# A change to a kernel

A Trainium2 kernel in raw Bass. Each change is traced through the code before it is run; then its result is given, and at the end why.

## The inputs

From the reference program:

~~~python
D_MODEL = 1024
BATCH = 1
SEQ = 256
DEPTH = 1
DEC_BATCH = 8
DEC_SEQ = 4
PAST_LEN = 256
PAGE_SIZE = 128
HEAD_DIM = 64
N_MIXERS = 4
MIX_W = D_MODEL
GROUP_W = MIX_W // N_MIXERS
H_A = GROUP_W // HEAD_DIM
H_B = GROUP_W // HEAD_DIM
H_C = GROUP_W // HEAD_DIM
H_D = GROUP_W // HEAD_DIM
LORA_W = 64
LORA_A = 64
LORA_G = 128
A_PROJ = 3 * GROUP_W + LORA_W + LORA_A + LORA_G
B_PROJ = 3 * GROUP_W + H_B
C_PROJ = 2 * GROUP_W
D_PROJ = 3 * GROUP_W
IN_W = A_PROJ + B_PROJ + C_PROJ + D_PROJ
IN_SPLITS = (A_PROJ, A_PROJ + B_PROJ, A_PROJ + B_PROJ + C_PROJ)
CHUNK = 128
Q_BLOCK = 128
DIL_PATTERNS = ((128, 1), (512, 4), (2048, 16))
DIL_MAX_WINDOW = 2048
N_MEM = 256
CA_HEADS = 4
CA_HEAD_DIM = D_MODEL // CA_HEADS
CA_W = CA_HEADS * CA_HEAD_DIM
PEER_HEADS = 8
PEER_DK = 256
N_KEYS = 128
N_EXPERTS = N_KEYS * N_KEYS
PEER_TOPK = 16
PEER_BLOCK = 128
FORGET_BIAS = 3.0
NORM_EPS = 1e-6
GN_EPS = 64e-5
NEG_INF = -1e30
kernel_name = "hybrid_rwkv7_fox_sgu_dilated_peer_step"
~~~

The reference program's inputs, by name, type and shape:

~~~text
x_prompt: float32 [1, 256, 1024]
x_sample: float32 [8, 4, 1024]
mem_prompt: float32 [1, 256, 1024]
state_a_wkv: float32 [1, 8, 4, 64, 64]
state_a_shift: float32 [1, 8, 1024]
cache_b_k: float32 [1, 20, 128, 4, 64]
cache_b_v: float32 [1, 20, 128, 4, 64]
cache_b_logf: float32 [1, 20, 128, 4]
cache_d_k: float32 [1, 8, 256, 4, 64]
cache_d_v: float32 [1, 8, 256, 4, 64]
cache_mem_k: float32 [1, 8, 256, 4, 256]
cache_mem_v: float32 [1, 8, 256, 4, 256]
page_table: int32 [8, 2]
norm_g: float32 [1, 3, 1024]
w_in: float32 [1, 1024, 3076]
b_f: float32 [1, 4]
a_mu: float32 [1, 1024]
a_w0: float32 [1, 256]
a_w2: float32 [1, 64, 256]
a_a0: float32 [1, 256]
a_a2: float32 [1, 64, 256]
a_g2: float32 [1, 128, 256]
a_kk: float32 [1, 256]
a_ka: float32 [1, 256]
a_rk: float32 [1, 4, 64]
a_lnw: float32 [1, 256]
a_lnb: float32 [1, 256]
c_lng: float32 [1, 256]
c_lnb: float32 [1, 256]
c_ws: float32 [1, 4, 128, 128]
c_bs: float32 [1, 4, 128]
out_g: float32 [1, 1024]
w_out: float32 [1, 1024, 1024]
ca_mem_g: float32 [1, 1024]
ca_wq: float32 [1, 1024, 1024]
ca_wk: float32 [1, 1024, 1024]
ca_wv: float32 [1, 1024, 1024]
ca_wo: float32 [1, 1024, 1024]
peer_wq: float32 [1, 1024, 2048]
peer_keys: float32 [1, 8, 2, 128, 128]
peer_u: float32 [1, 16384, 1024]
peer_v: float32 [1, 16384, 1024]
final_g: float32 [1024]
~~~

## The kernel

This version passes the check below. Parts that the changes do not touch are left out, as marked.

~~~python
from contextlib import ExitStack
import concourse.bass as bass
import numpy as np
from concourse import mybir
ALU = mybir.AluOpType
ACT = mybir.ActivationFunctionType
F32 = mybir.dt.float32
I32 = mybir.dt.int32
U32 = mybir.dt.uint32
X = mybir.AxisListType.X
P = 128
D = 1024
KC = D // P
T = 256
B, Q = 8, 4
TS = B * Q
N = T + TS
TILES = [(0, P), (P, P), (T, TS)]
HD = 64
# ... lines 20 to 23 left out
CH = 32
HEADS, TOPK, NK = 8, 16, 128
NEG = -1e30
EPS, GN_EPS = 1e-6, 64e-5
DIL = ((128, 1), (512, 4), (2048, 16))
def blocks(name, form, who, columns):
    return [(name, 256 * i, 256, form, who) for i in columns]
BLOCKS = (
    blocks("w_in", "F", "all", range(6))
    + [("w_in", 1536, 260, "T", "all"), ("w_in", 1796, 256, "F", "all"), ("w_in", 2052, 256, "T", "all"),
       ("w_in", 2308, 256, "F", "all"), ("w_in", 2564, 256, "F", "all"), ("w_in", 2820, 256, "T", "all")]
    + blocks("ca_wk", "F", "mem", range(4)) + blocks("ca_wv", "T", "mem", range(4))
    + blocks("w_out", "T", "A", range(4)) + blocks("w_out", "T", "B", range(4))
# ... lines 37 to 44 stand in the diff
RING = 3
GAP = 3
NIT = 18
SLOTS = NIT * 16
DGS = 4
WCOLS = 260
BQ, BK, CU, DQ, DK = 8, 10, 12, 14, 16
TBV, TLF, TCV, TDV, TW = 0, 256, 260, 516, 772
COLS_OF = {"all": (0, N), "A": (P, N), "B": (0, P), "mem": (0, MEM)}
# ... lines 54 to 58 left out
    for b, (name, c0, n, form, who) in enumerate(BLOCKS):
# ... lines 60 to 74 left out
def constants():
    i = np.arange(P)
    r, c = i[:, None], i[None, :]
    cols = {}
    cols["ident"] = (r == c) * 1.0
    cols["eps"] = np.tile([EPS, GN_EPS] * 8, (P, 1))
# ... lines 81 to 104 left out
    cols["lf_new_l"] = np.tile((nb[:, None] == mb[None]) & (nt[:, None] <= mt[None]), (4, 1)) * 1.0
    rhs = np.ones((TS, PAST + TS))
    rhs[:, PAST:] = nt[:, None] > nt[None]
    cols["lf_new_r"] = np.tile(rhs, (4, 1))
# ... lines 109 to 112 left out
        mult = sum(((off >= 0) & (off <= w) & (off % d == 0)) * 1.0 for w, d in DIL)
# ... lines 114 to 121 left out
    cols["iota16"] = np.tile(np.arange(16.0), (P, 1))
    cols["prow"] = i[:, None] * 1.0
    cols["groupsum"] = (r % TS == np.arange(TS)[None]) * 1.0
    where, at = {}, 0
    for k, v in cols.items():
        where[k] = (at, v.shape[1])
# ... lines 128 to 134 left out
    place, before, held, landings = [], [], {}, []
# ... lines 136 to 143 left out
PLACE, BEFORE, LANDINGS = ring_places()
# ... lines 145 to 151 left out
class Steps:
# ... lines 153 to 155 left out
    def sem(self, name):
        if name not in self.sems:
            self.sems[name] = self.new(name)
            self.order.setdefault(name, [])
        return self.sems[name]
    def inc(self, name, step=None):
        s = self.sem(name)
        self.order[name].append(step)
        return s, 1
    def at(self, name, step):
        s = self.sem(name)
        order = self.known.get(name)
        return s, 1 if order is None else order.index(step) + 1
    def now(self, name):
        return self.sem(name), len(self.order[name])
def sbuf_map(nc):
    m = {}
    at = [(nc.sbuf_base + 63) // 64 * 64]
    places = {}
    def put(name, *shape, dt=F32, rows=P):
        size = int(np.prod(shape)) * 4
        places[name] = at[0]
        m[name] = nc.alloc_sbuf_tensor_at(name, [rows, *shape], dt, offset=at[0])
        at[0] += (size + 63) // 64 * 64
        return m[name]
# ... lines 181 to 191 left out
    base = at[0]
# ... lines 193 to 196 left out
    at[0] = base
    put("hT", 18, N)
    put("hTok", 3, TW)
    at[0] = max(at[0], norms_end)
# ... lines 201 to 234 left out
    end, at[0] = at[0], mix
# ... lines 236 to 252 left out
    at[0] = max(at[0], end)
    at[0] = base
# ... lines 255 to 269 left out
    at[0] = peer
# ... lines 271 to 278 left out
    put("ts", 2, TOPK)
    put("ti", 2, TOPK, dt=U32)
    put("tif", 2, TOPK)
    put("bj", 2, TOPK, dt=U32)
    put("bji", 2, TOPK, dt=U32)
    put("bjf", 2, TOPK)
    put("ef", 2, TOPK)
    put("idx3", 3, TOPK, dt=U32)
    for name in ("bs", "ge", "gn", "act", "gl", "wv"):
        put(name, 2, TOPK)
    put("gs", 16)
    assert at[0] <= nc.sbuf_usable_end, at[0]
    at[0] = places["xT"]
    put("far", FAR, 2 * D)
    assert at[0] <= places["stat"], at[0]
    at[0] = places["YT"]
    put("qPa", KC, N)
    at[0] = places["const"] + 4 * CONST_AT["m_ab"][0]
    put("qPb", KC, N)
    assert at[0] <= places["const"] + 4 * CONST_AT["iota16"][0]
    return m
def build(nc, io, steps_known=None):
    ctx = ExitStack()
    with ctx:
        S = Steps(lambda n: ctx.enter_context(nc.semaphore(n)), steps_known)
        M = sbuf_map(nc)
        PS = ctx.enter_context(nc.psum_tensor("ps", [P, 8, 512], F32))
# ... lines 306 to 308 left out
def program(nc, io, S, M, PS, block):
    inc, at, now = S.inc, S.at, S.now
    def cst(name, rows=P, cols=None):
        a, n = CONST_AT[name]
        return M["const"][0:rows, a:a + (cols or n)]
# ... lines 314 to 319 left out
    xT, W, YT, stat, stage = M["xT"], M["W"], M["YT"], M["stat"], M["stage"]
# ... lines 321 to 328 left out
    ORDER = (
        [("lin", 0), ("mem_stat", None), ("lin", 1), ("lin", 2), ("mem_turn", None), ("lin", 3), ("rw_pre", None), ("rw_kk", None), ("rw_vec", None), ("rw_tile", 0), ("rw_tile", 1),
         ("lf_input", None), ("rw_scan", None), ("lf", None), ("decays", None), ("rw_tile", 2), ("rw_sample", None),
         ("rw_out", None), ("fill", 11), ("gsum", 0), ("attn", None), ("sgu_gate", None), ("gscale", (0, GA)),
         ("gscale", (0, GB)), ("sattn_soft", None), ("sgu_norm", None), ("sattn", None), ("sgu", 0), ("gsum", 1),
         ("sgu", 1), ("gsum", 3), ("sgu", 2), ("fill", 19), ("gsum", 2), ("gscale", (1, GA)), ("gscale", (3, GA)),
         ("gscale", (2, GA))]
        + [("lin", OUT_A), ("gscale", (1, GB)), ("lin", OUT_A + 1), ("gscale", (3, GB)), ("lin", OUT_A + 2), ("gscale", (2, GB))]
        + [("lin", OUT_A + 3), ("stat", (0, 1)), ("lin", OUT_B), ("part", 0), ("lin", OUT_B + 1)]
        + [("stat", (0, 2)), ("lin", OUT_B + 2), ("lin", OUT_B + 3), ("norm", (0, (1, 2))), ("stat", (0, 0))]
        + [("lin", Q_A + i) for i in range(4)] + [("norm", (0, (0,)))] + [("lin", Q_B + i) for i in range(4)]
# ... lines 340 to 347 stand in the diff
    keys, SA, dg = (M[k] for k in ("keys", "SA", "dg"))
    def row(n):
        s = PLACE[n]
        return M["near"][:, s, :] if s < NEAR else M["far"][:, s - NEAR, :]
# ... lines 352 to 358 stand in the diff
    CUNITS = [(h, qb) for qb in (1, 0) for h in range(4)]
    PART = hX[:].rearrange("p k n -> p (k n)")[:, 0:D]
    GN_BANK = (6, 7, 5, 4)
    SQUARES = [M["OS"][:].rearrange("p a b -> p (a b)")[:, 0:2 * N].rearrange("p (j n) -> p j n", j=2)] \
        + [M["SQ"][:, 2 * (g % 2):2 * (g % 2) + 2, :] for g in (1, 2, 3)]
# ... lines 364 to 397 left out
    def rows_of(kind, t):
        return TILES[t][1] if kind == "x" else P
    def follow(stages):
        for name, argument in ORDER:
            if name in stages:
# ... lines 403 to 410 stand in the diff
        sp.dma_start(M["pt"][:], io["page_table"].to_broadcast([P, B * 2])).then_inc(S.sem("pt_in"), 16)
        def load_block(b):
            name, c0, n = BLOCKS[b][0:3]
            if b >= RING:
                sp.wait_ge(S.sem("pe_lin"), LAST[b - RING])
            sp.dma_start(W[:, b % RING, 0:KC * n], io[name][D * c0:D * (c0 + n)].rearrange("(p x) -> p x", p=P))\
                .then_inc(S.sem(f"w{b % RING}_in"), 16)
        load_block(0)
        for t in range(2):
            sp.dma_start(M["xm"][:, t, :], io["mem_prompt"][t * P:(t + 1) * P, :]).then_inc(S.sem(f"xm{t}_in"), 16)
# ... lines 421 to 428 left out
        for a, n, name in ((0, GW, "c_lng"), (GW, GW, "c_lnb"), (2 * GW, 4, "b_f")):
            sp.dma_start(M["rows"][:, a:a + n], io[name].to_broadcast([P, n])).then_inc(S.sem("rows_in"), 16)
# ... lines 431 to 465 left out
        for t, (t0, m) in enumerate(TILES):
            sp.dma_start(X1[0:m, t, :], io["x_all"][t0:t0 + m, :]).then_inc(S.sem("X1_in"), 16)
        for r in range(3):
            sp.dma_start(gr[:, r, :], io["gains"][r:r + 1, :].to_broadcast([P, D])).then_inc(S.sem("gr_in"), 16)
# ... lines 470 to 473 left out
        for i, b in enumerate((0, 2, 4, 6, 1, 3, 5, 7)):
            load_block(Q_A + i)
            sp.dma_start(MR[:, b, :], io["mk_s"][b]).then_inc(S.sem(f"mr{b}_in"), 16)
        for b in (0, 2, 1, 3, 4, 6, 5, 7):
            sp.wait_ge(*at("pe_mr", ("k", b % 2)))
            sp.dma_start(MR[:, b, :], io["mv_s"][b]).then_inc(S.sem(f"mr{b}_in"), 16)
# ... lines 480 to 486 left out
        for g in range(4):
            sp.dma_start(gr[32 * g:32 * g + 32, 0, :], XN[0:TS, 2, :]).then_inc(S.sem("xs_in"), 16)
        for b in range(O_C + 2, len(BLOCKS)):
            load_block(b)
        for t in ROUND:
            t0, m = TILES[t]
            sp.wait_ge(*at("dve_fin", ("y", t)))
            sp.dma_start(io["o_y"][t0:t0 + m, :], X1[0:m, t, :]).then_inc(S.sem("out_sp"), 16)
        sp.wait_ge(S.sem("out_sp"), 16 * (n_out + 8))
    @block.tensor
    def _(pe):
        mm, tr = nc.tensor.matmul, nc.tensor.transpose
        npose, filled = [0], [KC * LAST[3]]
        def transposes(kind, t, src, m, done):
            for half in range(2):
# ... lines 502 to 506 left out
                ins.then_inc(*inc(done, npose[0]))
# ... lines 508 to 515 left out
        def product(u, k):
            b, cc, nn, t = UNITS[u]
            src = x_of_block(b)
            if k == 0:
                if u == LAST[b - 1] or u == 0:
                    pe.wait_ge(S.sem(f"w{b % RING}_in"), 16 * (b // RING + 1))
# ... lines 522 to 527 left out
            if t is None:
                lo, hi = COLS_OF[BLOCKS[b][4]]
# ... lines 530 to 572 left out
        def headsum(src, bank, step):
            for c in range(2):
                ins = mm(PS[:, bank + c, 0:N], cst("headsum"), src[:, c, :], start=True, stop=True)
            ins.then_inc(*inc("pe_rw", step))
# ... lines 577 to 586 left out
        def rw_tile(t):
# ... lines 588 to 620 left out
            def four(bank, lhs, rhs, step):
                for i in range(4):
                    ins = mm(PS[0:m, bank, i * m:(i + 1) * m], lhs(i), rhs(i), start=True, stop=True)
                ins.then_inc(*inc("pe_rw", (step, t)))
# ... lines 625 to 683 left out
            for cc in range(4):
                bank = (2, 3, 6, 7)[cc]
                rows = slice(CH * cc, CH * cc + CH)
# ... lines 687 to 752 left out
        def attn():
            for s in range(NA + 3):
# ... lines 755 to 781 left out
                if s >= 3:
# ... lines 783 to 785 left out
                    if u == 0:
                        pe.wait_ge(*at("act_gn", ("rms", 0)))
# ... lines 788 to 805 left out
        def sattn():
            for g, (kc, vc) in enumerate(((BK, TBV), (DK, TDV))):
# ... lines 808 to 819 left out
                for odd, c in ((0, 0), (0, 1), (1, 0), (1, 1)):
                    for j in range(4):
                        b, rows = 2 * j + odd, slice(32 * j, 32 * j + 32)
# ... lines 823 to 825 left out
                    for j in range(4):
                        b, rows = 2 * j + odd, slice(32 * j, 32 * j + 32)
# ... lines 828 to 839 left out
            for g, vc in enumerate((TBV, TDV)):
# ... lines 841 to 843 left out
                for j in range(2):
                    for kt in range(3):
                        for q in range(4):
                            b, rows = 4 * j + q, slice(32 * q, 32 * q + 32)
# ... lines 848 to 859 left out
        def gsum(g):
            pe.wait_ge(*at("act_gn", ("sq", g)))
# ... lines 862 to 869 left out
        def norm(argument):
            i, tiles = argument
            for t in tiles:
                m = TILES[t][1]
                pe.wait_ge(*at("dve_nx", (i, t)))
                for half in range(2):
# ... lines 876 to 879 left out
                    ins.then_inc(*inc("pe_nx", (i, t, half)))
            pe.wait_ge(*at("act_nx", (i, tiles[-1], 1)))
# ... lines 882 to 918 left out
        def scross_k():
            pe.wait_ge(*at("pool_cx", "q"))
            pe.wait_ge(*at("act_lin", ("unit", LAST[Q_B + 3])))
            for odd in range(2):
                for j in range(4):
                    pe.wait_ge(S.sem(f"mr{2 * j + odd}_in"), 16)
                for c in range(KC):
                    for j in range(4):
                        b, rows = 2 * j + odd, slice(32 * j, 32 * j + 32)
# ... lines 928 to 930 left out
        def scross_v():
# ... lines 932 to 937 left out
            for j in range(2):
                for b in range(4 * j, 4 * j + 4):
                    pe.wait_ge(S.sem(f"mr{b}_in"), 16 * 2)
                for half, kt in ((0, 0), (0, 1), (1, 0), (1, 1)):
                    for q in range(4):
                        b, rows, a = 4 * j + q, slice(32 * q, 32 * q + 32), kt * D + half * 512
# ... lines 944 to 955 left out
        def residual(t):
            m = TILES[t][1]
            for half in range(2):
                mm(PS[0:m, 2 + 2 * t + half, :], ident[0:m, 0:m], X1[0:m, t, half * 512:(half + 1) * 512],
                   start=True, stop=False, skip_group_check=True)
        def score(argument):
            h, who = argument
            if h == 0 and who == "A":
                pe.wait_ge(S.sem("keys_in"), 16)
            elif who == "A":
                pe.wait_ge(*at("act_s", ("A", h - 1)))
# ... lines 967 to 973 stand in the diff
                    if t < 2:
                        ps, a = PS[:, 6, :], (2 * (1 - t) + c) * NK
                    else:
                        ps, a = PS[32 * (h // 2):32 * (h // 2) + 32, 7, :], c * NK
                    ins = mm(ps[:, a:a + NK], qP(2 * h + c)[:, t0:t0 + m], keys[:, 2 * h + c, :], start=True, stop=True,
                             skip_group_check=t == 2)
            ins.then_inc(*inc("pe_s", (who, h)))
        def rounds(it):
# ... lines 982 to 997 stand in the diff
                    product(LAST[blocks[0] - 1] + x // KC, x % KC)
            if it < 5:
                score((3 + it, "A"))
            for b in work(it)[:] if it >= 5 else ():
                score((b - H_B, "B"))
        pe.wait_ge(*at("dve_xT", 5))
        STAGES = {
            "lin": linear, "mem_turn": lambda: turn(3, 5), "fill": fill, "rw_pre": rw_pre, "rw_kk": rw_kk,
# ... lines 1006 to 1010 left out
    def _(act):
        A = nc.scalar.activation
        act.wait_ge(S.sem("const0_in"), 16)
        def norm_stat(first, end):
            for i in range(first, end):
                kind, t = NORMS0[i]
                m = rows_of(kind, t)
                act.wait_ge(S.sem(f"{kind}{t}_in"), 16)
                if i >= 2:
                    act.wait_ge(*at("act_sq", i - 2))
                A(YT[0:m].rearrange("p a b -> p (a b)")[:, i % 2 * D:(i % 2 + 1) * D],
                  M[kind][0:m, t, :], ACT.Square, accum_out=stat[0:m, i:i + 1]).then_inc(*inc("act_sq", i))
                act.wait_ge(*at("act_sq", i))
                A(stat[0:m, 8 + i:9 + i], stat[0:m, i:i + 1], ACT.Sqrt, scale=1.0 / D,
                  bias=cst("eps", m, 1)).then_inc(*inc("act_rms", i))
# ... lines 1026 to 1037 left out
        def evacuate_units(first, end):
            for u in range(first, end):
# ... lines 1040 to 1042 left out
                lo, hi = COLS_OF[BLOCKS[b][4]]
                act.wait_ge(*at("pe_lin", ("unit", u + 1)))
                src, scale = PS[:, u % 2, 0:hi - lo], 1.0
                if name == "w_in" and t is None:
                    j = c0 // P if c0 < 1536 else (c0 - 1796) // P + CU if c0 < 2052 else (c0 - 2308) // P + DQ
                    dst = hT[:, j, :]
                    scale = HD ** -0.5 if j in (BQ, BQ + 1, DQ, DQ + 1) else 1.0
                elif name == "ca_wq":
                    dst, scale = hX[:, c0 // P, lo:hi], 256 ** -0.5
# ... lines 1052 to 1068 left out
        def rw_pre():
# ... lines 1070 to 1074 left out
            for step, name, bank, dst in (("sigw", "w0", 2, lw), ("siga", "a0", 4, aa)):
# ... lines 1076 to 1078 left out
                ins.then_inc(*inc("act_rw", step))
            act.wait_ge(*at("pe_rw", "lora_g"))
            A(gg[:], PS[:, 6:8, 0:N], ACT.Copy).then_inc(*inc("act_rw", "g"))
        def rw_kk():
            catch_up("kksq")
            act.wait_ge(*at("dve_rw", "kkm"))
            A(t2, t2, ACT.Sqrt).then_inc(*inc("act_rw", "kkr"))
            act.wait_ge(*at("dve_rw", "Gx"))
            A(Pi, Gc, ACT.Exp, scale=-1.0).then_inc(*inc("act_rw", "Pi"))
# ... lines 1088 to 1090 left out
        def rw_tile(t):
            m = TILES[t][1]
            def take(dst, bank, step):
                act.wait_ge(*at("pe_rw", (step, t)))
                A(quad(dst, m), PS[0:m, bank, 0:4 * m].rearrange("p (a b) -> p a b", a=4), ACT.Copy)\
                    .then_inc(*inc("act_rw", (step, t)))
# ... lines 1097 to 1126 left out
            A(U0n[0:m], PS[0:m, 7, 0:GW], ACT.Copy, scale=-1.0).then_inc(*inc("act_rw", ("u0n", t)))
# ... lines 1128 to 1134 left out
        def rw_out():
# ... lines 1136 to 1138 left out
            A(t1[:], Y0[:], ACT.Square).then_inc(*inc("act_rw", "ysq"))
            catch_up("ysq")
            act.wait_ge(*at("pe_rw", "var"))
            A(t2, PS[:, 2:4, 0:N], ACT.Sqrt, scale=1.0 / HD, bias=cst("eps")[:, 1:2]).then_inc(*inc("act_rw", "yrs"))
            catch_up("var")
        def lf_input():
            act.wait_ge(*at("dve_lf", "x"))
            for step, src, dst, kw in (("abs", 0, 12, {}), ("exp", 12, 12, {"scale": -1.0}), ("ln", 12, 12, {"bias": 1.0})):
                f = {"abs": ACT.Abs, "exp": ACT.Exp, "ln": ACT.Ln}[step]
                A(soft[:, dst:dst + 12], soft[:, src:src + 12], f, **kw).then_inc(*inc("act_lf", step))
                act.wait_ge(*now("act_lf"))
        def attn():
            for s in range(NA + 2):
                if s < NA:
                    w = P * (AUNITS[s][5] + 1)
                    act.wait_ge(*at("dve_at", ("sc", s)))
                    A(SC[:, s % 3, 0:w], SC[:, s % 3, 0:w], ACT.Exp, bias=soft[:, 24 + s % 2:25 + s % 2],
                      accum_out=soft[:, 26 + s % 2:27 + s % 2]).then_inc(*inc("act_at", ("p", s)))
# ... lines 1157 to 1177 left out
        def sgu_norm():
            for t, (t0, m) in enumerate(TILES):
                act.wait_ge(*at("dve_sg", ("var", t)))
                A(soft[0:m, 44 + t:45 + t], soft[0:m, 38 + t:39 + t], ACT.Sqrt, scale=1.0 / GW,
                  bias=cst("eps", m, 1)).then_inc(*inc("act_sg", ("rms", t)))
# ... lines 1183 to 1193 left out
        def gsum(g):
# ... lines 1195 to 1197 left out
            A(SQUARES[g], YT[:, 2 * g:2 * g + 2, :], ACT.Square).then_inc(*inc("act_gn", ("sq", g)))
            act.wait_ge(*at("pe_gn", g))
            A(M["RS"][:, g, :], PS[:, GN_BANK[g], 0:N], ACT.Sqrt, scale=1.0 / GW, bias=cst("eps")[:, 0:1])\
                .then_inc(*inc("act_gn", ("rms", g)))
        def stat_x(argument):
# ... lines 1203 to 1205 left out
            A(XN[0:m, t, :], X1[0:m, t, :], ACT.Square, accum_out=softx[0:m, t:t + 1]).then_inc(*inc("act_nq", (i, t)))
# ... lines 1207 to 1209 left out
        def norm(argument):
            i, tiles = argument
            for t in tiles:
                t0, m = TILES[t]
                for half in range(2):
                    act.wait_ge(*at("pe_nx", (i, t, half)))
                    A(xT[:, 4 * half:4 * half + 4, t0:t0 + m],
                      PS[:, 2 + 2 * t + half, :].rearrange("p (k m) -> p k m", k=4)[:, :, 0:m], ACT.Copy)\
                        .then_inc(*inc("act_nx", (i, t, half)))
        def cross():
            nu = len(CUNITS)
            for s in range(nu + 2):
                if s < nu:
# ... lines 1223 to 1225 left out
                    A(SCx[:, s % 3, :], PS[:, 2 + s % 2, 0:MEM], ACT.Exp, bias=softx[:, 8 + s % 2:9 + s % 2],
                      accum_out=softx[:, 10 + s % 2:11 + s % 2]).then_inc(*inc("act_cx", ("p", s)))
# ... lines 1228 to 1242 left out
                act.wait_ge(*at("pe_mr", ("v", j)))
                A(OX[:, j, :].rearrange("p (a n) -> p a n", a=2), PS[:, 2 + 2 * j:4 + 2 * j, :], ACT.Copy)\
                    .then_inc(*inc("act_cx", ("ox", j)))
        def score(argument):
            h, who = argument
            act.wait_ge(*at("pe_s", (who, h)))
# ... lines 1249 to 1255 stand in the diff
            else:
                dst, src = SA[:, first + h, :, :].rearrange("p a b -> p (a b)"), PS[:, 6, 2 * NK * (first // HEADS):][:, 0:2 * NK]
            A(dst, src, ACT.Copy).then_inc(*inc("act_s", (who, h)))
        def gate(it):
            par = it % 2
            act.wait_ge(*at("dve_idx", it))
            A(M["ge"][:, par, :], M["bs"][:, par, :], ACT.Exp, bias=M["gs"][:, par:par + 1],
              accum_out=M["gs"][:, 2 + par:3 + par]).then_inc(*inc("act_g", it))
        def rounds(it):
            par, t = it % 2, tile_of(it)
            m = TILES[t][1]
            for k in range(TOPK):
# ... lines 1268 to 1277 left out
                if n >= DGS:
                    act.wait_ge(*at("pe_v", n - DGS))
                A(dg[:, n % DGS, 0:m], ident if t < 2 else cst("groupsum"), ACT.Copy, scale=M["wv"][:, par, col_k])\
                    .then_inc(*inc("act_dg", n))
                blocks = work(it)
                step = KC // max(1, len(blocks))
# ... lines 1284 to 1286 left out
                if k == 10:
                    if it + 1 < NIT:
                        gate(it + 1)
                    if it in (HEADS, 2 * HEADS):
                        finish(ROUND[it // HEADS - 1])
            if work(it):
                evacuate_units(LAST[work(it)[-1]] - 1, LAST[work(it)[-1]])
            if it < 5:
# ... lines 1295 to 1301 stand in the diff
              accum_out=M["gs"][0:m, 4 + t:5 + t]).then_inc(*inc("act_fin", ("sq", t)))
            act.wait_ge(*at("act_fin", ("sq", t)))
            A(M["gs"][0:m, 8 + t:9 + t], M["gs"][0:m, 4 + t:5 + t], ACT.Sqrt, scale=1.0 / D, bias=cst("eps", m, 1))\
                .then_inc(*inc("act_fin", ("rms", t)))
        STAGES = {
            "lin": evacuate, "mem_stat": lambda: norm_stat(3, 5), "fill": fill, "rw_pre": rw_pre, "rw_kk": rw_kk,
            "rw_tile": rw_tile, "rw_scan": rw_scan, "rw_out": rw_out, "lf_input": lf_input, "attn": attn,
            "sgu_gate": sgu_gate, "sattn_soft": sattn_soft, "sgu_norm": sgu_norm, "sattn": sattn, "sgu": sgu,
            "gsum": gsum, "stat": stat_x, "norm": norm, "cross": cross, "scross_k": scross_k,
            "scross_v": scross_v, "score": score, "first": lambda i: gate(0) if i else None, "rounds": rounds, "finish": finish}
        follow(STAGES)
        nst = LAST[19] - LAST[11]
        for j in range(2):
            act.wait_ge(S.sem(f"out_stage{j}"), 16 * ((nst + 1 - j) // 2))
# ... lines 1316 to 1325 stand in the diff
                                xpose_bank(n + half).rearrange("p (k m) -> p k m", k=4)[:, :, 0:m],
                                colb(gain, 4 * half, 4 * half + 4, m), ALU.mult).then_inc(*inc(done, n + half))
        def normed(i):
            kind, t = NORMS0[i]
            m = rows_of(kind, t)
            dve.wait_ge(*at("act_rms", i))
            V.reciprocal(stat[0:m, 16 + i:17 + i], stat[0:m, 8 + i:9 + i]).then_inc(*inc("dve_rstd", i))
# ... lines 1333 to 1337 left out
        for first, end in ((0, 3), (3, 5)):
# ... lines 1339 to 1345 left out
        def link(ins, sem="dve_seq", step=None):
            ins.then_inc(*inc(sem, step))
            dve.wait_ge(*now(sem))
        TT = V.tensor_tensor
        STT = V.scalar_tensor_tensor
# ... lines 1351 to 1402 left out
        def rw_tile(t):
# ... lines 1404 to 1407 left out
            def masked(dst, bank, mask, step):
                dve.wait_ge(*at("pe_rw", (step, t)))
# ... lines 1410 to 1432 left out
            def add_R(bank, step, done, op=ALU.add):
                dve.wait_ge(*at("pe_rw", (step, t)))
# ... lines 1435 to 1513 left out
        def log_forget():
# ... lines 1515 to 1517 left out
            dve.wait_ge(*now("dve_lf"))
        def attn():
            for s in range(NA + 3):
                if s < NA:
                    qc, _, _, _, h, qb = AUNITS[s]
                    w = P * (qb + 1)
                    if qc == BQ:
# ... lines 1525 to 1532 left out
                        bias = cst("caus")[:, 256 - w:256]
                    else:
                        bias = cst(f"d_bias{h}{qb}")
# ... lines 1536 to 1555 left out
        def sgu_gate():
# ... lines 1557 to 1560 left out
            for t, (t0, m) in enumerate(TILES):
# ... lines 1562 to 1566 left out
                link(V.tensor_tensor_reduce(out=junk, in0=v, in1=v, scale=1.0, scalar=0.0, op0=ALU.mult, op1=ALU.add,
                                            accum_out=soft[0:m, 38 + t:39 + t]), "dve_sg", ("var", t))
        def sgu_norm():
            for t, (t0, m) in enumerate(TILES):
                v = VL[0:m, t, :]
                dve.wait_ge(*at("act_sg", ("rms", t)))
# ... lines 1573 to 1626 left out
        def gscale(argument):
            g, (lo, hi) = argument
            r = M["RS"][:, g, lo:hi]
            dve.wait_ge(*at("act_gn", ("rms", g)))
# ... lines 1631 to 1635 left out
        def add_units(b):
            for u in range(LAST[b - 1], LAST[b]):
                _, cc, nn, t = UNITS[u]
                c0 = BLOCKS[b][1]
                dve.wait_ge(*at("pe_lin", ("unit", u + 1)))
                if t < 2:
                    x = X1[:, t, c0:c0 + nn]
                    TT(x, x, PS[:, u % 2, 0:nn], ALU.add).then_inc(S.sem("dve_lin"), 1)
                else:
                    V.tensor_copy(PART[:, c0:c0 + nn], PS[:, u % 2, 0:nn]).then_inc(S.sem("dve_lin"), 1)
# ... lines 1646 to 1651 left out
        def part(i):
            dve.wait_ge(*at("pe_part", i))
            x = X1[0:TS, 2, :].rearrange("p (a n) -> p a n", a=2)
            TT(x, x, PS[0:TS, 2:4, :], ALU.add).then_inc(*inc("dve_part", i))
# ... lines 1656 to 1684 left out
        def scross_k():
            dve.wait_ge(*at("pe_mr", ("k", 1)))
            V.tensor_reduce(softx[:, 16:17], PS[:, 0, 0:MEM], X, ALU.max, negate=True).then_inc(*inc("dve_cx", "mxs"))
# ... lines 1688 to 1696 left out
                                   .rearrange("p (j x) -> p j x", j=2), c // 2, odd)
            ins.then_inc(*inc("dve_cx", "ys"))
        cur2, cand, cand2, eq, ts, ti, tif, bj, bji, bjf, ef, idx3, bs, gs = (
            M[k] for k in ("cur2", "cand", "cand2", "eq", "ts", "ti", "tif", "bj", "bji", "bjf", "ef", "idx3", "bs", "gs"))
        def topk(n):
            par = n % 2
# ... lines 1703 to 1709 stand in the diff
            dve.wait_ge(*now("dve_tk"))
            for c in range(2):
                V.max_index(ti[:, c, 0:8], ts[:, c, 0:8], SA[:, n, c, :])
                ins = V.match_replace(cur2[:, c, :], ts[:, c, 0:8], SA[:, n, c, :], -3e38)
            done(ins)
            yield
            dve.wait_ge(*now("dve_tk"))
# ... lines 1717 to 1719 left out
            dve.wait_ge(*now("dve_tk"))
            for c in range(2):
                V.max_index(ti[:, c, 8:16], ts[:, c, 8:16], cur2[:, c, :])
            done(TT(cand[:], ts[:, 0, :].unsqueeze(2).to_broadcast([P, TOPK, TOPK]),
                    ts[:, 1, :].unsqueeze(1).to_broadcast([P, TOPK, TOPK]), ALU.add))
            yield
            dve.wait_ge(*now("dve_tk"))
            V.tensor_copy(tif[:], ti[:])
# ... lines 1728 to 1734 stand in the diff
            done(V.max(bs[:, par, 8:16], flat2))
            yield
            dve.wait_ge(*now("dve_tk"))
# ... lines 1738 to 1766 stand in the diff
            link(V.reciprocal(gs[:, 12 + par:13 + par], gs[:, 2 + par:3 + par]))
            V.tensor_scalar(M["gn"][:, par, :], M["ge"][:, par, :], gs[:, 12 + par:13 + par], None, ALU.mult)\
                .then_inc(*inc("dve_g", it))
        def first(n):
# ... lines 1771 to 1778 stand in the diff
            par, t = it % 2, tile_of(it)
            x = XN[:, t, :] if t < 2 else gr[:, 0, :]
            if it == 2 * HEADS:
                dve.wait_ge(S.sem("xs_in"), 16 * 4)
            later = topk(it + 2) if it + 2 < NIT else iter(())
            for k in range(TOPK):
                n = it * TOPK + k
                dve.wait_ge(S.sem(f"row{PLACE[n]}_in"), LANDINGS[n])
                u = row(n)[:, 0:D]
                V.tensor_tensor_reduce(out=u, in0=u, in1=x, scale=1.0, scalar=0.0, op0=ALU.mult, op1=ALU.add,
                                       accum_out=M["act"][:, par, k:k + 1]).then_inc(*inc("dve_u", n))
                next(later, None)
                if k == 13 and it + 1 < NIT:
# ... lines 1792 to 1798 stand in the diff
            STT(X1[0:m, t, :].rearrange("p (a b) -> p a b", a=2), PS[0:m, 2 + 2 * t:4 + 2 * t, :], gs[0:m, 14:15],
                gr[0:m, 2, :].rearrange("p (a b) -> p a b", a=2), ALU.mult, ALU.mult).then_inc(*inc("dve_fin", ("y", t)))
        STAGES = {
            "lin": linear_add, "rw_pre": rw_pre, "rw_kk": rw_kk, "rw_vec": rw_vec, "rw_tile": rw_tile,
            "rw_scan": rw_scan, "rw_sample": rw_sample, "rw_out": rw_out, "lf_input": lf_input, "lf": log_forget, "decays": decays,
            "attn": attn, "sgu_gate": sgu_gate, "sattn_soft": sattn_soft, "sgu_norm": sgu_norm, "sattn": sattn,
            "sgu": sgu, "gscale": gscale, "part": part, "stat": stat_x, "cross": cross, "scross_k": scross_k,
            "scross_v": scross_v, "first": first, "rounds": rounds, "finish": finish}
        follow(STAGES)
    @block.gpsimd
    def _(pool):
        G = nc.gpsimd
        pool.wait_ge(*at("dve_sa", "idx"))
        for i in range(B * 2):
            G.indirect_dma_start(M["lfg"][:, i, :], None, io["lf_pool"],
                                 bass.IndirectOffsetOnAxis(ap=M["idx"][:, i:i + 1], axis=0)).then_inc(S.sem("glf_in"), 16)
# ... lines 1815 to 1817 left out
        G.memset(ST[:, 0, :, :], 0.0).then_inc(*inc("pool_rw", "zero"))
# ... lines 1819 to 1834 left out
        G.memset(QB[:], 0.0).then_inc(*inc("pool_sa", "z"))
        pool.wait_ge(*now("pool_sa"))
# ... lines 1837 to 1847 left out
        G.memset(QX[:], 0.0).then_inc(*inc("pool_cx", "z"))
        pool.wait_ge(*now("pool_cx"))
        for c in range(KC):
            pool.wait_ge(*at("act_lin", ("unit", LAST[Q_A - 1] + c + 1)))
            for par in range(2):
                a = par * 16 + c // 2 * Q
                ins = G.tensor_copy(QX[:, par::2, c, a:a + Q], hX[:, c, T:N].rearrange("p (b q) -> p b q", q=Q)[:, par::2, :])
        ins.then_inc(*inc("pool_cx", "q"))
        pool.wait_ge(*at("dve_cx", "ys"))
# ... lines 1857 to 1871 stand in the diff
    import concourse.bacc as bacc
    from concourse.bass_utils import run_bass_kernel_spmd
    f = {k: np.asarray(v) for k, v in inputs.items()}
    ins, outs = {}, {}
    ins["x_all"] = np.concatenate([f["x_prompt"].reshape(T, D), f["x_sample"].reshape(TS, D)])
    ins["mem_prompt"] = f["mem_prompt"].reshape(MEM, D)
# ... lines 1878 to 1883 left out
        ins[k] = np.concatenate([f[k][0][:, c0:c0 + n].reshape(KC, P, n).transpose(1, 0, 2).ravel()
                                 for c0, n in sorted({(b[1], b[2]) for b in BLOCKS if b[0] == k})])
# ... lines 1886 to 1919 left out
        io = {}
# ... lines 1921 to 1946 left out
~~~

## The check

Each version is built for the chip and then run in the instruction-level simulator with its race detector on. The run must end, and the outputs must be finite and agree with the reference within bounds. A version can fail by a data race, a semaphore race, a deadlock, NaN or inf, wrong values, a read of memory that it has not written, or a refusal by the build. The simulator fills memory that was never written with NaN and refuses most reads of bytes that still belong to an earlier tile.

## Change 1, to the kernel above

~~~diff
--- before.py
+++ after.py
@@ -37,8 +37,8 @@
     + blocks("ca_wq", "F", "A", range(4)) + blocks("ca_wq", "F", "B", range(4))
     + blocks("ca_wo", "T", "A", range(4)) + blocks("ca_wo", "T", "B", range(2))
     + blocks("peer_wq", "F", "A", range(1)) + blocks("ca_wo", "T", "B", range(2, 4))
-    + blocks("peer_wq", "F", "A", range(1, 3)) + blocks("peer_wq", "F", "all", range(3, 8))
-    + blocks("peer_wq", "F", "B", range(3))
+    + blocks("peer_wq", "F", "A", range(1, 2)) + blocks("peer_wq", "F", "all", range(2, 8))
+    + blocks("peer_wq", "F", "B", range(2))
 )
 OUT_A, OUT_B, Q_A, Q_B, O_A, O_B, O_C, H_B = 20, 24, 28, 32, 36, 40, 43, 52
 HEAD_A = (42, 45, 46, 47, 48, 49, 50, 51)
@@ -340,8 +340,8 @@
         + [("scross_k", None), ("cross", None), ("scross_v", None)] + [("lin", O_A + i) for i in range(4)]
         + [("stat", (1, 1)), ("lin", O_B), ("part", 1), ("lin", O_B + 1), ("stat", (1, 2)), ("norm", (1, (1, 2)))]
         + [("lin", HEAD_A[0]), ("score", (0, "A")), ("lin", O_C), ("lin", O_C + 1), ("first", 0), ("stat", (1, 0))]
-        + [("lin", HEAD_A[1]), ("score", (1, "A")), ("lin", HEAD_A[2]), ("score", (2, "A"))]
-        + [("residual", 1), ("norm", (1, (0,))), ("first", 1)]
+        + [("lin", HEAD_A[1]), ("score", (1, "A")), ("residual", 1), ("norm", (1, (0,))), ("lin", HEAD_A[2]),
+           ("score", (2, "A")), ("first", 1)]
         + [("rounds", it) for it in range(NIT)] + [("finish", 2)])
     X1, XN, gr, hX, QX, MK, MV, MR, SCx, PTx, SSx, PTy, softx = (
         M[k] for k in ("X1", "XN", "gr", "hX", "QX", "MK", "MV", "MR", "SCx", "PTx", "SSx", "PTy", "softx"))
@@ -352,7 +352,7 @@
     def tile_of(it):
         return ROUND[it // HEADS]
     def work(it):
-        return [HEAD_A[3 + it]] if it < 5 else [H_B, H_B + 1] if it == 5 else [H_B + 2] if it == 6 else []
+        return [HEAD_A[3 + it]] if it < 5 else [H_B, H_B + 1] if it == 5 else []
     def qP(chunk):
         return M["qPa" if chunk < KC else "qPb"][:, chunk % KC, :]
     OX = MK[:].rearrange("p c m -> p (c m)").rearrange("p (j n) -> p j n", j=2)
@@ -403,8 +403,8 @@
                 stages[name](*(() if argument is None else (argument,)))
     @block.sync
     def _(sp):
+        sp.dma_start(M["x"][:, 0, :], io["x_all"][0:P, :]).then_inc(S.sem("x0_in"), 16)
         sp.dma_start(M["const"][:, 0:CFIRST], io["const"][:, 0:CFIRST]).then_inc(S.sem("const0_in"), 16)
-        sp.dma_start(M["x"][:, 0, :], io["x_all"][0:P, :]).then_inc(S.sem("x0_in"), 16)
         sp.dma_start(M["x"][:, 1, :], io["x_all"][P:T, :]).then_inc(S.sem("x1_in"), 16)
         sp.dma_start(M["x"][0:TS, 2, :], io["x_all"][T:N, :]).then_inc(S.sem("x2_in"), 16)
         sp.dma_start(M["cols"][:], io["cols"]).then_inc(S.sem("cols_in"), 16)
@@ -967,7 +967,7 @@
             else:
                 pe.wait_ge(*at("act_s", ("B", h - 1) if h else ("A", 7)))
             pe.wait_ge(*at("act_lin", ("unit", LAST[HEAD_A[h] if who == "A" else H_B + h])))
-            tiles = (1, 2) if who == "A" and h < 3 else (1, 2, 0) if who == "A" else (0,)
+            tiles = (1, 2) if who == "A" and h < 2 else (1, 2, 0) if who == "A" else (0,)
             for c in range(2):
                 for t in tiles:
                     t0, m = TILES[t]
@@ -982,16 +982,20 @@
             t = tile_of(it)
             m = TILES[t][1]
             if it == HEADS:
-                pe.wait_ge(*at("act_s", ("B", 2)))
+                pe.wait_ge(*at("act_s", ("B", 1)))
                 residual(2)
             if it == HEADS - 1:
                 residual(0)
             for k in range(TOPK):
                 n = it * TOPK + k
                 pe.wait_ge(*at("act_dg", n))
+                if n == SLOTS - 1:
+                    pe.wait_ge(S.sem("last_v_in"), 16)
                 for half in range(2):
                     ins = mm(PS[0:m, 2 + 2 * t + half, :], dg[:, n % DGS, 0:m], row(n)[:, D + half * 512:D + (half + 1) * 512],
                              start=False, stop=False, skip_group_check=True)
+                    if n == SLOTS - 1 and half == 0:
+                        ins.then_inc(*inc("pe_v", "half"))
                 ins.then_inc(*inc("pe_v", n))
                 blocks = work(it)
                 for x in range(len(blocks) * k, len(blocks) * (k + 1)):
@@ -1249,7 +1253,7 @@
             if who == "A":
                 rows = slice(32 * (h // 2), 32 * (h // 2) + 32)
                 A(SA[rows, 16 + h % 2, :, :].rearrange("p a b -> p (a b)"), PS[rows, 7, 0:2 * NK], ACT.Copy)
-            n = 1 if who == "A" and h < 3 else 2
+            n = 1 if who == "A" and h < 2 else 2
             first = HEADS if who == "B" else 0
             if n == 2 and who == "A":
                 dst, src = SA[:, h:h + 9:8, :, :].rearrange("p t a b -> p t (a b)"), PS[:, 6, :].rearrange("p (t n) -> p t n", t=2)
@@ -1295,7 +1299,21 @@
                 score((3 + it, "A"))
             for b in work(it) if it >= 5 else ():
                 score((b - H_B, "B"))
+        def finish_last():
+            gs = M["gs"]
+            A(stat[:, 31:32], cst("eps")[:, 0:1], ACT.Sqrt)
+            for half, step in enumerate(("half", SLOTS - 1)):
+                act.wait_ge(*at("pe_v", step))
+                A(XN[0:TS, 2, half * 512:(half + 1) * 512], PS[0:TS, 6 + half, :], ACT.Square,
+                  accum_out=gs[0:TS, 6 + half:7 + half]).then_inc(*inc("act_fin", ("sq", 2, half)))
+            act.wait_ge(*at("act_fin", ("sq", 2, 1)))
+            act.wait_ge(*at("dve_fin", "bias"))
+            A(gs[0:TS, 10:11], gs[0:TS, 7:8], ACT.Sqrt, scale=1.0 / D, bias=gs[0:TS, 6:7])\
+                .then_inc(*inc("act_fin", ("rms", 2)))
         def finish(t):
+            if t == 2:
+                finish_last()
+                return
             m = TILES[t][1]
             act.wait_ge(*at("pe_v", min(HEADS * (ROUND.index(t) + 1), NIT) * TOPK - 1))
             A(XN[0:m, t, :].rearrange("p (a b) -> p a b", a=2), PS[0:m, 2 + 2 * t:4 + 2 * t, :], ACT.Square,
@@ -1316,10 +1334,11 @@
     @block.vector
     def _(dve):
         V = nc.vector
-        dve.wait_ge(S.sem("cols_in"), 16)
         def feature_major(n, kind, t, dst, gain, done):
             m = rows_of(kind, t)
             t0 = TILES[t][0]
+            if n == 0:
+                dve.wait_ge(S.sem("cols_in"), 16)
             for half in range(2):
                 dve.wait_ge(*at("pe_xT", n + half))
                 V.tensor_tensor(dst[:, 4 * half:4 * half + 4, t0:t0 + m],
@@ -1703,7 +1722,31 @@
             flat, flat2 = (a[:].rearrange("p a b -> p (a b)") for a in (cand, cand2))
             def done(ins):
                 ins.then_inc(*inc("dve_tk"))
-            dve.wait_ge(*at("act_s", ("A", n) if n < HEADS else ("B", min(n - HEADS, 2))))
+            def experts(lo, hi):
+                n_k = hi - lo
+                V.tensor_scalar(bji[:, 0, lo:hi], bj[:, 0, lo:hi], 4, None, ALU.logical_shift_right)
+                done(V.tensor_scalar(bji[:, 1, lo:hi], bj[:, 0, lo:hi], 15, None, ALU.bitwise_and))
+                yield
+                dve.wait_ge(*now("dve_tk"))
+                done(V.tensor_copy(bjf[:, :, lo:hi], bji[:, :, lo:hi]))
+                yield
+                dve.wait_ge(*now("dve_tk"))
+                for c in range(2):
+                    ins = TT(eq[:, c, lo:hi, :], bjf[:, c, lo:hi].unsqueeze(2).to_broadcast([P, n_k, TOPK]),
+                             cst("iota16").unsqueeze(1).to_broadcast([P, n_k, TOPK]), ALU.is_equal)
+                done(ins)
+                yield
+                dve.wait_ge(*now("dve_tk"))
+                for c in range(2):
+                    ins = TT(eq[:, c, lo:hi, :], eq[:, c, lo:hi, :],
+                             tif[:, c, :].unsqueeze(1).to_broadcast([P, n_k, TOPK]), ALU.mult)
+                done(ins)
+                yield
+                dve.wait_ge(*now("dve_tk"))
+                done(V.tensor_reduce(ef[:, :, lo:hi], eq[:, :, lo:hi, :], X, ALU.add))
+                yield
+                dve.wait_ge(*now("dve_tk"))
+            dve.wait_ge(*at("act_s", ("A", n) if n < HEADS else ("B", min(n - HEADS, 1))))
             V.max(ts[:, 0, 0:8], SA[:, n, 0, :])
             done(V.max(ts[:, 1, 0:8], SA[:, n, 1, :]))
             yield
@@ -1728,7 +1771,12 @@
             done(V.max(bs[:, par, 0:8], flat))
             yield
             dve.wait_ge(*now("dve_tk"))
-            V.max_index(bj[:, 0, 0:8], bs[:, par, 0:8], flat)
+            done(V.max_index(bj[:, 0, 0:8], bs[:, par, 0:8], flat))
+            if n == 0:
+                dve.wait_ge(*now("dve_tk"))
+                yield from experts(0, 8)
+                STT(idx3[:, 0, 0:8], ef[:, 0, 0:8], float(NK), ef[:, 1, 0:8], ALU.mult, ALU.add)\
+                    .then_inc(*inc("dve_idx", "first"))
             done(V.match_replace(flat2, bs[:, par, 0:8], flat, -3e38))
             yield
             dve.wait_ge(*now("dve_tk"))
@@ -1738,29 +1786,11 @@
             done(V.max_index(bj[:, 0, 8:16], bs[:, par, 8:16], flat2))
             yield
             dve.wait_ge(*now("dve_tk"))
-            V.tensor_scalar(bji[:, 0, :], bj[:, 0, :], 4, None, ALU.logical_shift_right)
-            done(V.tensor_scalar(bji[:, 1, :], bj[:, 0, :], 15, None, ALU.bitwise_and))
-            yield
-            dve.wait_ge(*now("dve_tk"))
-            done(V.tensor_copy(bjf[:], bji[:]))
-            yield
-            dve.wait_ge(*now("dve_tk"))
-            for c in range(2):
-                ins = TT(eq[:, c, :, :], bjf[:, c, :].unsqueeze(2).to_broadcast([P, TOPK, TOPK]),
-                         cst("iota16").unsqueeze(1).to_broadcast([P, TOPK, TOPK]), ALU.is_equal)
-            done(ins)
-            yield
-            dve.wait_ge(*now("dve_tk"))
-            for c in range(2):
-                ins = TT(eq[:, c, :, :], eq[:, c, :, :], tif[:, c, :].unsqueeze(1).to_broadcast([P, TOPK, TOPK]), ALU.mult)
-            done(ins)
-            yield
-            dve.wait_ge(*now("dve_tk"))
-            done(V.tensor_reduce(ef[:], eq[:], X, ALU.add))
-            yield
-            dve.wait_ge(*now("dve_tk"))
+            lo = 8 if n == 0 else 0
+            yield from experts(lo, TOPK)
             V.tensor_scalar(gs[:, par:par + 1], bs[:, par, 0:1], -1.0, None, ALU.mult)
-            STT(idx3[:, n % 3, :], ef[:, 0, :], float(NK), ef[:, 1, :], ALU.mult, ALU.add).then_inc(*inc("dve_idx", n))
+            STT(idx3[:, n % 3, lo:], ef[:, 0, lo:], float(NK), ef[:, 1, lo:], ALU.mult, ALU.add)\
+                .then_inc(*inc("dve_idx", n))
         def shares(it):
             par = it % 2
             dve.wait_ge(*at("act_g", it))
@@ -1771,8 +1801,8 @@
             if n == 0:
                 link(V.memset(gs[:], 0.0))
             for i, _ in enumerate(topk(n)):
-                if n == 0 and i in (5, 10):
-                    add_units(O_C + i // 10)
+                if n == 0 and i in (11, 13):
+                    add_units(O_C + (i - 11) // 2)
             if n:
                 shares(0)
         def rounds(it):
@@ -1792,7 +1822,25 @@
                     shares(it + 1)
                 if k == 13 and it in (HEADS, 2 * HEADS):
                     finish(ROUND[it // HEADS - 1])
+        def finish_last():
+            for half, step in enumerate(("half", SLOTS - 1)):
+                cols = slice(half * 512, (half + 1) * 512)
+                dve.wait_ge(*at("pe_v", step))
+                ins = TT(X1[0:TS, 2, cols], PS[0:TS, 6 + half, :], gr[0:TS, 2, cols], ALU.mult)
+                if half == 0:
+                    dve.wait_ge(*at("act_fin", ("sq", 2, 0)))
+                    V.tensor_scalar(gs[0:TS, 6:7], gs[0:TS, 6:7], 1.0 / D, EPS, ALU.mult, ALU.add)\
+                        .then_inc(*inc("dve_fin", "bias"))
+            ins.then_inc(*inc("dve_fin", "scaled"))
+            dve.wait_ge(*at("act_fin", ("rms", 2)))
+            link(V.reciprocal(gs[0:TS, 14:15], gs[0:TS, 10:11]))
+            dve.wait_ge(*at("dve_fin", "scaled"))
+            V.tensor_scalar(X1[0:TS, 2, :], X1[0:TS, 2, :], gs[0:TS, 14:15], None, ALU.mult)\
+                .then_inc(*inc("dve_fin", ("y", 2)))
         def finish(t):
+            if t == 2:
+                finish_last()
+                return
             m = TILES[t][1]
             dve.wait_ge(*at("act_fin", ("rms", t)))
             link(V.reciprocal(gs[0:m, 14:15], gs[0:m, 8 + t:9 + t]))
@@ -1857,15 +1905,21 @@
         for n in range(SLOTS):
             it, k = divmod(n, TOPK)
             if k == 0:
-                pool.wait_ge(*at("dve_idx", it))
+                pool.wait_ge(*at("dve_idx", it if it else "first"))
+            if n == 8:
+                pool.wait_ge(*at("dve_idx", 0))
             if BEFORE[n] is not None:
                 pool.wait_ge(*at("pe_v", BEFORE[n]))
             elif PLACE[n] >= NEAR:
                 pool.wait_ge(*at("act_lin", ("unit", LAST[-1])))
-                pool.wait_ge(*at("act_s", ("B", 2)))
-            G.indirect_dma_start(row(n), None, io["peer_uv"],
-                                 bass.IndirectOffsetOnAxis(ap=M["idx3"][:, it % 3, k:k + 1], axis=0))\
-                .then_inc(S.sem(f"row{PLACE[n]}_in"), 16)
+                pool.wait_ge(*at("act_s", ("B", 1)))
+            where = bass.IndirectOffsetOnAxis(ap=M["idx3"][:, it % 3, k:k + 1], axis=0)
+            if n < SLOTS - 1:
+                G.indirect_dma_start(row(n), None, io["peer_uv"], where).then_inc(S.sem(f"row{PLACE[n]}_in"), 16)
+            else:
+                G.indirect_dma_start(row(n)[:, 0:D], None, io["peer_uv"][:, 0:D], where)\
+                    .then_inc(S.sem(f"row{PLACE[n]}_in"), 16)
+                G.indirect_dma_start(row(n)[:, D:], None, io["peer_uv"][:, D:], where).then_inc(S.sem("last_v_in"), 16)
 def feature_columns(a):
     return np.ascontiguousarray(np.asarray(a, np.float32).reshape(-1, P).T)
 def kernel(**inputs):
~~~

### Trace

1. The hunks in order.
 - BLOCKS: block 46 (`peer_wq` columns 512..767) goes from "A" to "all". The trailing "B" list drops from three blocks to two.
 - ORDER: `residual` 1 and `norm` (1,(0,)) move ahead of `lin` HEAD_A[2].
 - `work`: iteration 6 becomes empty.
 - SP: the `x0_in` and `const0_in` loads swap.
 - PE `score`: tile sets split at h < 2.
 - PE `rounds`: waits ("B",1); new `last_v_in` wait and a "half" step on `pe_v`.
 - ACT `score`: `n` splits at h < 2. ACT and DVE get `finish_last` (banks 6 and 7, `gs` columns 6, 7, 10, 14, `stat` column 31).
 - DVE: the `cols_in` wait moves. `topk` gets `experts` and an early `dve_idx` "first". `add_units` moves to i = 11 and 13.
 - Pool: the first 8 gathers wait "first"; the last gather is cut in two.

2. Block numbers. Block 42 is `peer_wq` 0, and 43 and 44 are `ca_wo`. Then 45 is column block 1 and 46..51 are column blocks 2..7. "B" is 52 and 53, so the length is 54. `HEAD_A = (42, 45, 46, ...)` and `H_B = 52` still match. `work` gives 47..51 for it 0..4 and `[52, 53]` for it 5. SP loads `range(O_C + 2, len(BLOCKS))` = 45..53. Every loaded block is used once.

3. Does block 46 read tile 0 of `xT` before it is written? "all" covers columns 0..287. PE now runs norm (1,(0,)) before lin 46, and `norm` ends with `pe.wait_ge(*at("act_nx", (i, tiles[-1], 1)))`. That closes it. The 288 fp32 of a unit fit one bank.

4. Does the evacuation of block 46 overwrite something live? It writes chunks 4 and 5 of `qPa`, laid over YT, now in columns 0..127 too. Lin O_C and O_C+1 precede it on PE, and ACT waits for block 46's own units. Matmuls complete in program order by the Trainium skill (TensorE: Matmul & The Clock Gate), so older reads are finished.

5. Residual 1 writes banks 4 and 5 (2 + 2·1 + half), while norm of tile 0 uses banks 2 and 3. The previous ACT reads of banks 4 and 5 are covered by the `act_nx` (1,2,1) wait that ended norm (1,(1,2)). Score uses 6 and 7. Nothing overlaps.

6. Scores.
 - A, h = 0 and 1: tile 1 only in bank 6, columns 0..255. ACT has n = 1 and copies that range.
 - A, h = 2: tiles 1, 2, 0; bank 6 holds 512 columns, and ACT writes SA at `h:h + 9:8` = 2 and 10.
 - B, h = 0 and 1: SA 8 and 9 from offset 256.
 - `topk(10)` waits ("B",1), and ACT writes that after all A steps, so SA 10..15 are covered, as are 16 and 17.
 - Residual 2 at it 8 overwrites banks 6 and 7 after ("B",1), the last score read.

7. Far rows lie over `xT`, W and the front part of YT, where `qPa` is laid. Their gate is `LAST[-1]`, now block 53, plus ("B",1). Both name steps that exist and are last.

8. Is there a cycle in the new order? PE stops in norm (1,(0,)) for `dve_nx` (1,0). DVE reaches stat (1,0) after `first(0)`, which needs act_s ("A",0) and the O_C units, both earlier on PE. ACT's stat (1,0) also comes earlier. No cycle.

9. The yields of `topk(0)`: 0 max, 1 replace, 2 (partly unseen), 3 cand, 4 bs max, 5..9 in `experts(0, 8)`, 10 replace, 11 max, 12 index, 13..17 in the second `experts`. So i = 11 and 13 both occur, and `(i - 11) // 2` gives 0 and 1. For n ≥ 2 there are 13 yields as before. The fourteenth `next`, at k = 13, emits the index.

10. Data inside `experts`: `bj` 0..7 is written with `done`, then `dve.wait_ge(*now("dve_tk"))`. Each later stage waits in turn. `tif` precedes the waited max. The final slice `ef[:, 0, lo:]` matches `idx3[:, n % 3, lo:]`: 8 wide for n = 0, 16 otherwise. `match_replace` still finds `cand` intact.

11. Pool at n = 0..7 reads idx3 columns 0..7 after "first" (value 1). At n = 8 it waits `dve_idx` 0 (value 2). DVE writes only columns 8..15 meanwhile. Gathers now can start before the O_C products finish. Do near rows cover the source of those products? `x_of_block` and the place of `near` are left out. The "A"/"B" split of `qPa` over YT suits a source in YT, which `near`, built elsewhere, need not touch; nothing printed shows an overlap.

12. SP and `cols_in`: ACT waits `const0_in` itself, so the swap only changes timing. The DVE wait sits at n = 0 before the first `colb` read. `normed` as printed reads only `stat`; lines 1333 to 1345 are partly left out.

13. The last gather. Row 287 is split at D; the first half increments its `row` semaphore by 16, as `LANDINGS` expects, and DVE reads only `[:, 0:D]`. PE waits `last_v_in` ≥ 16 before reading the second half. Both wait for `BEFORE[287]` through the same Pool queue. The source is now a column slice with row pitch 2D. Whether the index multiplier stays the pitch is builder behaviour that the Trainium skill does not say. This is a real risk for values or a refusal.

14. `pe_v` order: 0..286, "half", 287. "half" is 288 and step 287 is 289, so `at("pe_v", n - DGS)` is unchanged for all earlier steps.

15. `finish_last` arithmetic: gs 6 and 7 hold the two sums. DVE turns 6 into sum/D + EPS after ("sq",2,0). ACT waits "bias" and takes sqrt(gs7/D + gs6), then DVE takes the reciprocal and scales after "scaled". That equals the old product. ACT's second square needs only `pe_v`, so the cross waits form no cycle. `stat` column 31 lies beyond the printed uses; the width is left out.

16. Banks in `finish_last`. After "half", PE writes bank 7 while ACT and DVE read bank 6, so PE is separate. ACT Square and DVE TT both read bank 6, partitions 0..31, with no order between them, and then bank 7. The Trainium skill (PSUM — Partial Sum Buffer) says two reading engines on one bank and quadrant collide on silicon. The check is a simulator with a race detector. Two reads of unchanged bytes are not a data race, since neither changes what the other gets, though the definition of a bank conflict could include them. This stays open as the strongest hazard.

17. Weighing. Counts, waits, score columns and the new index path close. Three things are unsettled: the unordered ACT and DVE reads of banks 6 and 7, which would fail as a bank conflict if the detector counts reads; the sliced indirect source; and the unseen place of `near`. The riskiest new access is the PE read of row 287's second half, closed by `pe.wait_ge(S.sem("last_v_in"), 16)`. The forecast is a narrow pass, with a bank conflict as the next likeliest result.

Verdict before the run: it passes the check (chance of passing: 60 in 100).

### Result

The version was refused by the build.

~~~text
AssertionError: indirect_dma_start: the indexed AP [[2048, 16384], [1, 1024]] (in_ when in_offset is given, out when out_offset is given) must be contiguous. The chip reads each indexed row at base + index * (product of the sizes after the offset axis) and ignores the AP's strides. Index a contiguous view instead, for example flatten the tensor and multiply the indices by the real row stride.
  line 1983, in kernel: steps = build(nc, declare(nc), steps)
  line 307, in build: program(nc, io, S, M, PS, block)
  line 1856, in program: @block.gpsimd
  line 1920, in _: G.indirect_dma_start(row(n)[:, 0:D], None, io["peer_uv"][:, 0:D], where)\
~~~

## Trying a fix

Step 13 found it: `peer_uv[:, 0:D]` is the refused [[2048, 16384], [1, 1024]], whose rows would be taken 1024 apart; `[:, D:]` repeats the slip. A contiguous [32768, 1024] view needs indices 2e and 2e + 1, which `bji`, free after the last `topk`, can hold.

~~~diff
--- before.py
+++ after.py
@@ -1789,4 +1789,10 @@
             lo = 8 if n == 0 else 0
             yield from experts(lo, TOPK)
+            if n == NIT - 1:
+                done(STT(bjf[:, 0, TOPK - 1:TOPK], ef[:, 0, TOPK - 1:TOPK], float(NK), ef[:, 1, TOPK - 1:TOPK],
+                         ALU.mult, ALU.add))
+                dve.wait_ge(*now("dve_tk"))
+                for c in range(2):
+                    V.tensor_scalar(bji[:, c, TOPK - 1:TOPK], bjf[:, 0, TOPK - 1:TOPK], 2.0, float(c), ALU.mult, ALU.add)
             V.tensor_scalar(gs[:, par:par + 1], bs[:, par, 0:1], -1.0, None, ALU.mult)
             STT(idx3[:, n % 3, lo:], ef[:, 0, lo:], float(NK), ef[:, 1, lo:], ALU.mult, ALU.add)\
@@ -1918,7 +1924,8 @@
                 G.indirect_dma_start(row(n), None, io["peer_uv"], where).then_inc(S.sem(f"row{PLACE[n]}_in"), 16)
             else:
-                G.indirect_dma_start(row(n)[:, 0:D], None, io["peer_uv"][:, 0:D], where)\
-                    .then_inc(S.sem(f"row{PLACE[n]}_in"), 16)
-                G.indirect_dma_start(row(n)[:, D:], None, io["peer_uv"][:, D:], where).then_inc(S.sem("last_v_in"), 16)
+                halves = io["peer_uv"][:, :].rearrange("e (h d) -> e h d", h=2).rearrange("e h d -> (e h) d")
+                for c, landed in enumerate((f"row{PLACE[n]}_in", "last_v_in")):
+                    where = bass.IndirectOffsetOnAxis(ap=M["bji"][:, c, TOPK - 1:TOPK], axis=0)
+                    G.indirect_dma_start(row(n)[:, c * D:(c + 1) * D], None, halves, where).then_inc(S.sem(landed), 16)
 def feature_columns(a):
     return np.ascontiguousarray(np.asarray(a, np.float32).reshape(-1, P).T)
~~~

The view is contiguous, and 2e and 2e + 1 times 1024 reach the two halves of expert row e. The indices stay below 32768, exact in fp32. They are written before the last `dve_idx` increment that Pool waits for, and no later `topk` overwrites them. No space is added. Hidden risks remain: the unordered reads of banks 6 and 7, the width of `stat`, and the earlier gathers into `near`. A pass is likelier than not. Chance of passing: 69 in 100.

The patched version failed with a data race.

~~~text
PsumBankConflict: PSUM bank conflict (core 0): Activation READ(ps) and the earlier DVE READ(ps) both use PSUM bank 6, partitions 0-31, and nothing orders them: the earlier instruction is DVE instruction #1546 and engine Activation is only synchronized with DVE instructions through #1545. Two engines may not access one 2048-byte PSUM bank within the same 32-partition quadrant at the same time, reads included and whether or not their bytes overlap (here partitions 0-31 on DVE and 0-31 on Activation): the bank is one single-ported RAM per partition and the hardware does not arbitrate. On trn2 the NEFF runs to completion and NRT reports TRAINIUM_NC_ERROR_TYPE_PSUM_COLLISION (NRT_EXEC_COMPLETED_WITH_ERR, code 1004), a colliding read can return corrupted data and a colliding Activation or DVE write is mostly dropped; measured for every pairing of a PE write, an Activation read or write and a DVE read or write in one block, clean across quadrants and across banks. Order the two with a semaphore wait, or put them on different banks. (neuron-cc's scheduler fences such pairs, in a pass concour
~~~

### A second try, on top of the first

The run shows the first fault gone: the build accepted the view, and the conflict it hid shows, the one left open in step 16. The message, cut at its end, names Activation's READ of `ps` bank 6, partitions 0-31, against DVE instruction #1546; Activation is synchronized only through #1545. In the new `finish_last`, both engines wait for `pe_v` "half". ACT then squares bank 6 while DVE's `TT` multiplies it; DVE waits for ("sq", 2, 0) only after that. Bank 7 repeats the slip after step `SLOTS - 1`. A repair has to order both pairs. Making DVE wait for ("sq", 2, half) before each `TT` suffices; ACT's squares depend on no DVE step of `finish_last`, so no cycle forms, and the early square stays.

~~~diff
--- before.py
+++ after.py
@@ -1833,7 +1833,7 @@
                 cols = slice(half * 512, (half + 1) * 512)
                 dve.wait_ge(*at("pe_v", step))
+                dve.wait_ge(*at("act_fin", ("sq", 2, half)))
                 ins = TT(X1[0:TS, 2, cols], PS[0:TS, 6 + half, :], gr[0:TS, 2, cols], ALU.mult)
                 if half == 0:
-                    dve.wait_ge(*at("act_fin", ("sq", 2, 0)))
                     V.tensor_scalar(gs[0:TS, 6:7], gs[0:TS, 6:7], 1.0 / D, EPS, ALU.mult, ALU.add)\
                         .then_inc(*inc("dve_fin", "bias"))
~~~

Each DVE read of bank 6 or 7 now follows ACT's read of the same bank, and ACT reads neither again. The first wait still precedes the change of `gs` column 6, and the bias step still precedes DVE's wait for the second square, so ACT's root can proceed. Semaphore counts and space do not change. What remains is a value error or another race that this one hid; a pass is likely. Chance of passing: 84 in 100.

The patched version passed the check.

The passing run shows that the outputs agree with the reference within the check's bounds with the doubled indices, and that the order satisfies the detector; the patched version was not run on a chip. The patch cures both faults. It gives up the overlap of ACT's square and DVE's multiplication on one bank, which the bank rule forbids anyway. The other parts of the change stay. The bank 7 wait was not tested alone.

## Why change 1 failed

Two rules decide the case. By the build's message, the chip addresses an indexed row by the sizes after the offset axis and ignores strides, so a column slice cannot be indexed. The kernel before the change passed `io["peer_uv"]` whole, which protected this gather.

By the Trainium skill (PSUM — Partial Sum Buffer), two engines may not use one bank and quadrant at once, and two reads collide too: the colliding readers mostly get wrong data on silicon. Before the change `finish` made DVE wait for `("rms", t)`, which follows ACT's square, before it read PSUM.

On a chip. The build refuses this version, so no program exists and nothing reaches a chip.

The trace in hindsight. Step 13 reached the first fault and left it open, and step 17 forecast a pass although this was one of its three unsettled points. Step 17 also named a bank conflict, not a refusal, as the next likeliest result, and the access that it called the riskiest, the PE read of row 287's second half, appears in neither message. The slice's pitch of 2·D against a row of D was visible in `io["peer_uv"][:, 0:D]`.

Step 16 found the second fault and called it the strongest hazard, although the sliced source of step 13 is what stopped the build. It weakened the point by arguing that reads of unchanged bytes are not a data race. The first try's run settled it: the detector counts two unordered reads of one bank as a conflict. The PSUM page that the step named had already given the rule, and its own finding of "no order between them" was enough to forecast a failure.

To carry over. When an indirect DMA indexes a slice or another strided view, compare the pitch of the indexed AP with the product of its sizes after the offset axis. If they differ, the index needs a contiguous view, and must be rescaled to that view's rows where these are not the rows it counted before. When two engines read one PSUM bank and quadrant, look for a wait between them, just as for a write.
